# A change to a kernel

A Trainium2 kernel in raw Bass. Each change is traced through the code before it is run; then its result is given, and at the end why.

## The inputs

From the reference program:

~~~python
D_MODEL = 1024
BATCH = 1
SEQ = 512
DEPTH = 1
GLA_HEADS = 4
GLA_DK = 128
GLA_DV = 256
GLA_GATE_RANK = 16
GLA_TAU = 16.0
GLA_CHUNK = 64
NSA_HEADS = 8
NSA_GROUPS = 2
NSA_REP = NSA_HEADS // NSA_GROUPS
NSA_DH = 64
NSA_CMP_LEN = 32
NSA_CMP_STRIDE = 16
NSA_SLC_LEN = 64
NSA_N_SEL = 16
NSA_WINDOW = 512
NSA_Q_BLOCK = 128
D_FF = 2816
RMS_EPS = 1e-6
NEG = -1e30
GLA_QK_W = GLA_HEADS * GLA_DK
GLA_V_W = GLA_HEADS * GLA_DV
NSA_Q_W = NSA_HEADS * NSA_DH
NSA_KV_W = NSA_GROUPS * NSA_DH
NSA_GATE_W = NSA_HEADS * 3
IN_SPLITS = (GLA_QK_W, GLA_QK_W, GLA_V_W, GLA_V_W, GLA_GATE_RANK,
             NSA_Q_W, NSA_KV_W, NSA_KV_W, NSA_KV_W, NSA_KV_W, NSA_KV_W, NSA_KV_W,
             NSA_GATE_W, D_MODEL, D_MODEL)
IN_WIDTH = 4 * GLA_QK_W // 2 + 2 * GLA_V_W + GLA_GATE_RANK + NSA_Q_W + 6 * NSA_KV_W + NSA_GATE_W + 2 * D_MODEL
GRID_W = 64
D_MIX = D_MODEL
D_CONV = D_MIX // 2
D_ATTN = D_MIX - D_CONV
HEAD_DIM = 64
N_HEADS = D_ATTN // HEAD_DIM
CONV_WIDTH = 31
def setup_inputs(seed=0):
    out = dict(first_inputs(seed))
    for name, value in second_inputs(seed + 1).items():
        if name != "x":
            out[name + "_2"] = value
    return out
def setup_inputs(seed=0):
    import zlib
    import numpy as np
    out = dict(_drawn_inputs(seed))
    spreads = {}
    factors = {'nsa_cmp_pe_k': 8.0,
     'norm1_g_2': 8.0,
     'q_norm_g_2': 8.0,
     'k_norm_g_2': 8.0,
     'rpb_2': 8.0,
     'dw_bias_2': 20.001,
     'conv_ln_g_2': 29.197,
     'conv_ln_b_2': 31.276,
     'norm2_g_2': 5.865}
    for name, (base, spread) in spreads.items():
        noise = np.random.default_rng([zlib.crc32(name.encode()), seed]).standard_normal(out[name].shape)
        drawn = base * np.exp(spread * noise) if base else spread * noise
        out[name] = jnp.asarray(drawn.astype(out[name].dtype))
    for name, factor in factors.items():
        out[name] = (out[name] * factor).astype(out[name].dtype)
    return out
~~~

## The kernel

This version passes the check below. Parts that the changes do not touch are left out, as marked.

~~~python
import functools
from contextlib import ExitStack
import numpy as np
import concourse.bass as bass
from concourse import mybir
ALU = mybir.AluOpType
ACT = mybir.ActivationFunctionType
F32 = mybir.dt.float32
F32R = mybir.dt.float32r
I32 = mybir.dt.int32
AX = mybir.AxisListType
P = 128
S = 512
# ... lines 14 to 18 left out
EPS = 1e-6
NEG = -1e30
GH, DK, DV, RANK, TAU, CH = 4, 128, 256, 16, 16.0, 64
# ... lines 22 to 36 left out
GV, GQ, GK, MISC = 0, 8, 12, 16
# ... lines 38 to 46 left out
NBANK = 4
class Phase:
    def __init__(self, name, nt, k, c0, t0, b0):
        self.name, self.nt, self.k, self.c0, self.t0, self.b0 = name, nt, k, c0, t0, b0
# ... lines 51 to 87 left out
PV_COLS = [("g_mix_pre", KD), ("g_mix_post", KD), ("g_ffn_pre", KD), ("g_ffn_post", KD),
           ("g_norm1", KD), ("g_norm2", KD), ("b_alpha", GH), ("gla_g", DV // P),
# ... lines 90 to 96 left out
CT_COLS = [("ident", P), ("ones", P), ("sel", KD * NACH), ("reset", S), ("causal64", P), ("bias0", S), ("bias1", S),
# ... lines 98 to 103 left out
def constants():
# ... lines 105 to 110 left out
    put("ones", np.ones((P, P)))
# ... lines 112 to 137 left out
def two_blocks_kernel(nc, A):
    with ExitStack() as ctx:
# ... lines 140 to 142 left out
        def sem(name):
            if name not in sems:
                sems[name] = ctx.enter_context(nc.semaphore(name))
            return sems[name]
# ... lines 147 to 157 left out
        sq = sb("sq", [P, 2, S])
# ... lines 159 to 169 left out
        pj = sb("pj", [P, 35, S], F32, sc1)
# ... lines 171 to 186 left out
        with ExitStack() as gla:
            bT = sb("bT", [P, GH, S], F32, gla)
            qe = sb("qe", [P, S], F32, gla)
            ke = sb("ke", [P, S], F32, gla)
            kd = sb("kd", [P, S], F32, gla)
            kdS = sb("kdS", [P, TT, P], F32, gla)
            vS = sb("vS", [P, TT, DV], F32, gla)
            attnT = sb("attnT", [P, TT, P], F32, gla)
            st = sb("st", [P, NCH - 1, DV], F32, gla)
            dec = sb("dec", [P, NCH], F32, gla)
        with ExitStack() as nsa:
            sb("bT_kept", [P, GH, S], F32, nsa)
# ... lines 199 to 212 left out
        rs4 = [sq[:, 0, :], sq[:, 1, :], ssum[:], spare[:]]
        v_by_token = pj[:, GV:GV + 2 * TT, :].rearrange("p (t a) s -> p t (a s)", t=TT)
        sg = pj[:, 0:KD, :]
        sgn = pj[:, KD:2 * KD, :]
        zT = pj[:, KD:2 * KD, :]
# ... lines 218 to 245 left out
        B = [ctx.enter_context(nc.psum_tensor(f"bank{i}", [P, S], F32)) for i in range(8)]
# ... lines 247 to 255 left out
        ident, ones = cst("ident"), cst("ones")
# ... lines 257 to 279 left out
            if len(WINDOWS[j]) == 1:
                return gview_of(r)[:, 1 + br, i:i + 1, :]
            return gview_of(r)[:, 1 + br, i:last[1] + 1:last[1] - i, :] if last[0] == br else gview_of(r)[:, 1 + br:2 + last[0], i, :]
        def gview_of(r):
            return gates[:].rearrange("p i (g r b) -> p r b i g", g=NG, r=NR)[:, r]
        def upd_bank(c):
# ... lines 286 to 292 stand in the diff
        M_DONE = (1, 2, 4, 5)
        OG_ROOM = KD - sum(M_DRAIN)
        MBANK = (1, 7)
        SBANK, TBANK, OBANK = (2, 3), (0, 4), (5, 6)
        def over_slot(n):
            return keys[:, n - MISC, :]
        KX = {(0, 0, 0): over_slot(KCT), (0, 1, 0): over_slot(VCT), (0, 1, 1): over_slot(VST), (0, 0, 1): over_slot(KST),
              (1, 0, 0): over_slot(VWT), (1, 1, 0): keys_too[:], (1, 1, 1): over_slot(MISC), (1, 0, 1): over_slot(KWT)}
        KSRC = (pj[:, KST, :], pj[:, KWT, :])
# ... lines 302 to 311 left out
        def _(sp):
            def load(c_slot, c_wait, block0):
                if c_wait is not None:
                    sp.wait_ge(sem("w_lo"), c_wait)
                sp.dma_start(raw[:, c_slot, :], A["w"][:, bass.ds(block0 * P, CW)])\
# ... lines 317 to 352 left out
                sp.wait_ge(sem("bank_free"), NBANK + PH["dn2"].t0 + kt + 1)
# ... lines 354 to 356 left out
        def _(pool):
# ... lines 358 to 383 left out
            def head_root(h):
                pool.wait_ge(sem("gla_rs"), GH + h + 1)
                rs, t = rs4[h], nx[:]
                linked(pool.tensor_tensor(t, rs, rs, ALU.mult))
                linked(pool.tensor_tensor(t, t, bT[:, h, :], ALU.mult))
                linked(pool.tensor_scalar(t, t, -0.25, 0.75, ALU.mult, ALU.add))
                linked(pool.tensor_tensor(rs, rs, t, ALU.mult))
            def head_gated(h):
                for e in range(2):
                    o = pj[:, GQ + h if e == 0 else GK + h, :]
                    r_ = pj[:, GRR + 2 * h + e, :]
# ... lines 395 to 398 left out
            for h in range(GH):
                low((m + 2 * h) % 2, m + 2 * h + 1)
                head_gated(h)
                if h < GH - 1:
                    low((m + 2 * h + 1) % 2, m + 2 * h + 2)
                    head_root(h + 1)
            pool.wait_ge(sem("gla_fin"), 2 * GH)
            lows(m + 2 * GH - 1, PH["gu1"].c0 + 2)
# ... lines 407 to 410 left out
            def add_taps(t, n):
                for u in range(t, t + n):
                    pool.wait_ge(sem("conv_mul"), u + 1)
                    pool.wait_ge(sem("conv_add"), u + 1)
                    pool.tensor_tensor(yT[:, 3, :], yT[:, 3, :], tmp[:, u % 2, :], ALU.add)\
# ... lines 416 to 422 left out
        def _(act):
# ... lines 424 to 428 left out
                    act.wait_ge(sem("chunk_done"), used)
# ... lines 430 to 432 left out
                    act.wait_ge(sem("chunk_done"), it * p.nc4 + (p.c0 + j + 1))
# ... lines 434 to 437 left out
                act.wait_ge(sem("chunk_done"), it * p.nc4 + (p.c0 + j + 1))
# ... lines 439 to 442 left out
                act.wait_ge(sem("chunk_done"), it * per + (p.c0 + j + 1))
# ... lines 444 to 450 left out
                                act.wait_ge(sem("chunk_done"), it * p.nc4 + (p.c0 + q + 1))
# ... lines 452 to 472 left out
            def square(n, src, it=0, wait=None):
# ... lines 474 to 477 left out
                act.activation(sq[:, n % 2, :], src(), ACT.Square).then_inc(sem("sq_ready"), 1)
            def rsqrt(n, bank, width, summed, r=nr[:], guess=None):
                act.wait_ge(*summed)
                act.activation(r, bank, ACT.Ln, scale=1.0 / width, bias=vec("eps")).then_inc(sem("ln_ready"), 1)
                act.wait_ge(sem("ln_ready"), n)
                act.activation(r if guess is None else guess, r, ACT.Exp, scale=-0.5).then_inc(sem("nr_ready"), 1)
            def high_of_x(use, gain, ready=None, norm=None, beside=False, kts=range(KD)):
                for kt in kts:
                    if ready is not None:
                        act.wait_ge(sem(ready), kt + 1)
                    act.activation(aH[:, kt, :], xT[:, kt, :], ACT.Copy, scale=vec(gain, kt))\
# ... lines 489 to 500 left out
            def high_of_first(kt):
                act.wait_ge(sem(f"x_landed{kt if kt < 2 else kt // 2 * 2}"), 16)
                act.activation(aH[:, kt, :], xT[:, kt, :], ACT.Copy, scale=vec("g_mix_pre", kt)).then_inc(sem("h1_hi"), 1)
# ... lines 504 to 522 left out
            def group(p, base, tiles=4):
                for q in range(tiles * p.nc4 // 4):
                    ahead(p, base * p.nc4 // 4 + q)
# ... lines 526 to 552 left out
            group(p, 12)
# ... lines 554 to 561 left out
            def log_gate(h):
                act.wait_ge(sem("alpha_z"), h + 1)
                if h >= 2:
                    act.wait_ge(sem("b_ready"), h - 1)
                lnb = tmp[:, h % 2, :]
                act.activation(lnb, B[ALPHA_BANK[h]][:], ACT.Abs, bias=vec("b_alpha", h)).then_inc(sem("la_act"), 1)
                act.wait_ge(sem("la_act"), 3 * h + 1)
                act.activation(lnb, lnb, ACT.Exp, scale=-1.0).then_inc(sem("la_act"), 1)
                act.wait_ge(sem("la_act"), 3 * h + 2)
                act.activation(lnb, lnb, ACT.Ln, bias=1.0).then_inc(sem("la_act"), 1)
            log_gate(0)
            log_gate(1)
            group(p, 16, 2)
            act.wait_ge(sem("kin_ready"), 4)
            act.wait_ge(sem("v_S"), 2)
            high_of_keys(0)
            high_of_keys(1)
            group(p, 18, 2)
# ... lines 580 to 602 stand in the diff
                    act.activation(sq[:, e, :], B[e][:], ACT.Square).then_inc(sem("gla_sq"), 1)
            def queries(r):
# ... lines 605 to 617 stand in the diff
            def root_of_heads():
                act.wait_ge(sem("gla_head"), GH + 1)
                for h in range(GH):
                    act.activation(rs4[h], bT[:, h, :], ACT.Ln).then_inc(sem("gla_rs"), 1)
                for h in range(GH):
                    act.wait_ge(sem("gla_rs"), h + 1)
                    act.activation(rs4[h], rs4[h], ACT.Exp, scale=-0.5).then_inc(sem("gla_rs"), 1)
                act.preload_act_table_set("exp_and_others")
            def tanh_of_r(n):
                act.wait_ge(sem("bank_free"), NBANK + PH["mgn"].t0)
                if n >= 2:
                    act.wait_ge(sem("r_silu"), n - 1)
                act.activation(tmp[:, n % 2, :], pj[:, GRR + n, :], ACT.Tanh, scale=0.5).then_inc(sem("r_tanh"), 1)
            def probabilities(r, j):
                k = r * (PER_R - 1) + j - 1
                done = maxima_before(r, j)
                for g in range(NG):
                    for u, (_, _, cols) in enumerate(windows(j)):
# ... lines 636 to 638 left out
                        act.activation(p, p, ACT.Exp, scale=-1.0, bias=nmx[:, k % 2, u, g:g + 1],
                                       accum_out=rsum[:, k % 2, u, g:g + 1]).then_inc(sem("nsa_exp"), 1)
            def over_sums(r, j):
                k = r * (PER_R - 1) + j - 1
                act.wait_ge(sem("nsa_gsc"), k + 1)
                for g in range(NG):
                    for u, (_, _, cols) in enumerate(windows(j)):
                        p = pS[:, k % 2, g, cols]
                        act.activation(p, p, ACT.Copy, scale=gsc[:, k % 2, u, g:g + 1]).then_inc(sem("nsa_p"), 1)
            def heads_out(r):
                act.wait_ge(sem("nsa_pv"), (r + 1) * PER_R)
                act.activation(pj[:, NQ + r, :], B[OBANK[r % 2]][:], ACT.Copy).then_inc(sem("nsa_out"), 1)
            for s, (r, j) in enumerate(NSTEPS):
                if j == 0:
                    act.wait_ge(sem("cmp_sub"), r + 1)
                    act.activation(scS[:], scS[:], ACT.Exp, scale=2.0 ** -r).then_inc(sem("cmp_exp"), 1)
# ... lines 655 to 672 left out
            act.wait_ge(sem("gla_fin"), 2 * GH)
            act.wait_ge(sem("og_room"), 1)
            for kt in range(KD):
                if kt == OG_ROOM:
                    act.wait_ge(sem("chunk_done"), PH["mgn"].c0 + 2 * KD)
                act.activation(aH[:, kt, :], pj[:, GRR + kt, :], ACT.Copy).then_inc(sem("og_hi"), 1)
# ... lines 679 to 681 left out
                act.wait_ge(sem("bank_free"), NBANK + PH["mgn"].t0 + tiles)
                act.activation(dst, dst, ACT.Sigmoid).then_inc(sem("gates_mix"), 1)
            def gate_and_split():
                gate(sgn, 2 * KD)
                act.wait_ge(sem("nsa_out"), NR)
                for kt in range(KD // 2):
                    act.activation(onH[:, kt, :], pj[:, NQ + kt, :], ACT.Copy).then_inc(sem("on_hi"), 1)
            gemm(PH["pg"], mid=(lambda: gate(sg, KD), gate_and_split))
            def high_mix(it, t):
                act.wait_ge(sem("pn_mix"), it * 4 + (t + 1))
                act.activation(aH[:, bass.ds(it * 4 + t, 1), :], B[(PH["pn"].t0 + t) % NBANK][:].unsqueeze(1), ACT.Copy)\
# ... lines 693 to 706 left out
            def swiglu(p, before, norm, by_k=False):
                def silu(it, j):
                    act.wait_ge(sem("ff_gate"), it * 2 + (before + j + 1))
                    act.activation(sq[:, j, :], sq[:, j, :], ACT.Silu).then_inc(sem("ff_silu"), 1)
                def high_f(it, j):
                    act.wait_ge(sem("ff_f"), it * 2 + (before + j + 1))
                    act.activation(fH[:, bass.ds(it * 2 + j, 1), :], tmp[:, j, :].unsqueeze(1), ACT.Copy)\
# ... lines 714 to 754 left out
                act.wait_ge(sem("bank_free"), NBANK + p.t0 + t + 1)
# ... lines 756 to 759 left out
            def square_of_head(kind, pp):
# ... lines 761 to 764 left out
                act.activation(sq[:, "qk".index(kind), :], pk[:, slot_of(kind, pp), :], ACT.Square).then_inc(sem("qk_sq"), 1)
            def head_roots(pp):
# ... lines 767 to 769 left out
                act.activation(hroot, B[6][:, 0:4 * TT], ACT.Ln, scale=1.0 / DH, bias=vec("eps")).then_inc(sem("qk_ln"), 1)
                act.wait_ge(sem("qk_ln"), pp + 1)
                act.activation(hroot, hroot, ACT.Exp, scale=-0.5).then_inc(sem("qk_exp"), 1)
            def head_roots_wide(pp):
                act.wait_ge(sem("qk_root"), pp + 1)
                for of in range(2):
                    act.activation(hwide[:, of].rearrange("p t (h d) -> p t h d", h=2),
                                   hroot[:, 2 * TT * of:2 * TT * (of + 1)].rearrange("p (t h) -> p t h", h=2).unsqueeze(3)
                                   .to_broadcast([P, TT, 2, DH]),
                                   ACT.Copy, scale=(DH ** -0.5, 1.0)[of]).then_inc(sem("qk_wide"), 1)
            def probabilities(s):
                for hf in range(2):
                    act.wait_ge(sem("na_max"), 2 * s + hf + 1)
                    act.activation(p2[:, s % 3, hf, :], p2[:, s % 3, hf, :], ACT.Exp, scale=-1.0, bias=nm2[:, s, hf:hf + 1],
                                   accum_out=rs2[:, s, hf:hf + 1]).then_inc(sem("na_exp"), 1)
            def over_sums(s):
                act.wait_ge(sem("na_rec"), s + 1)
                for hf in range(2):
                    act.activation(p2[:, s % 3, hf, :], p2[:, s % 3, hf, :], ACT.Copy, scale=rs2[:, s, hf:hf + 1])\
# ... lines 789 to 795 left out
            def taps(u0, n):
                for u in range(u0, u0 + n):
                    act.wait_ge(sem("conv_add"), u)
                    act.activation(tmp[:, u % 2, :], up[:, 3, u:u + S], ACT.Copy, scale=pv[:, w + u:w + u + 1])\
# ... lines 800 to 810 left out
            for t in range(1, NT2):
# ... lines 812 to 835 left out
                if t == 4:
                    act.wait_ge(sem("conv_in"), 2)
                    act.activation(yT[:, 3, :], up[:, 3, 0:S], ACT.Identity, scale=pv[:, w:w + 1], bias=vec("dw_bias", 3))\
# ... lines 839 to 855 left out
            def tanh_of_conv(j):
                act.wait_ge(sem("conv_x"), j + 1)
                act.activation(sq[:, j % 2, :], yT[:, j, :], ACT.Tanh, scale=0.5).then_inc(sem("conv_tanh"), 1)
            def high_of_conv(j):
                act.wait_ge(sem("conv_silu"), j + 1)
                act.activation(aH[:, j, :], yT[:, j, :], ACT.Copy, scale=0.5).then_inc(sem("conv_hi"), 1)
# ... lines 862 to 890 left out
            def square_and_high(t):
                square(n5 + 4 + t, lambda: xT[:, t, :], wait=(sem("bank_free"), NBANK + q.t0 + t + 1))
                if t == 4:
                    act.wait_ge(sem("out2_conv"), 1)
                act.activation(aH[:, (t + 4) % KD, :], xT[:, t, :], ACT.Copy, scale=vec("g_norm2", t)).then_inc(sem("h4_hi"), 1)
# ... lines 896 to 909 left out
        def _(pe):
# ... lines 911 to 915 left out
                        pe.wait_ge(sem("bank_free"), it * 4 + (p.t0 + base + t + 1))
# ... lines 917 to 933 left out
                            mm.then_inc(sem("chunk_done"), 1)
# ... lines 935 to 950 left out
                        pe.wait_ge(sem("bank_free"), it * per + (NBANK + p.t0 + t - ago))
# ... lines 952 to 957 left out
                        mm.then_inc(sem("chunk_done"), 1)
                return mm
            def token_sums(out, src, start, stop):
                for t in range(TT):
                    mm = pe.matmul(out[:, t:t + 1], src[:, t * P:(t + 1) * P], ones[:, 0:1], start=start and t == 0, stop=stop,
                                   skip_group_check=True)
                return mm
            def total_with_last(used, bank):
# ... lines 966 to 968 left out
                token_sums(bank, sq[:, (used - 1) % 2, :], False, True).then_inc(sem("sum_ready"), 1)
            def idle_products(n):
                for _ in range(n):
                    pe.matmul(B[7][:], ones, ct[:, 0:S], start=True, stop=True, skip_group_check=True)
# ... lines 973 to 977 left out
            def total(used, bank):
                pe.wait_ge(sem("sq_used"), used)
                pe.matmul(bank[:], ones, ssum[:], start=True, stop=True).then_inc(sem("sum_ready"), 1)
# ... lines 981 to 985 left out
            def group(g, tiles=4, **kw):
                tile_products(p, 0, 4 * g, tiles, aH, aL, **kw)
            pe.wait_ge(sem("bank_free"), NBANK)
# ... lines 989 to 1008 left out
                    mm.then_inc(sem("chunk_done"), 1)
# ... lines 1010 to 1014 left out
                    pe.wait_ge(sem("bank_free"), NBANK + 1)
                tile_products(p, 0, t, 1, aH, aL, alone=B[in1_bank(t)], idle=True)
            group(2)
            pe.wait_ge(sem("ct_landed"), 48)
            pe.wait_ge(sem("bank_free"), NBANK + p.t0 + 8)
            for tile, bank, name in ((VST, B[4], "v_T"), (VWT, B[5], "v_T"), (MISC, B[6], "gate_T")):
                for t in range(TT):
                    mm = pe.transpose(bank[:, t * P:(t + 1) * P], pj[:, tile, t * P:(t + 1) * P], ident)
# ... lines 1023 to 1034 left out
                            pe.wait_ge(sem("bank_free"), p.t0 + 4 * g + t + 1)
# ... lines 1036 to 1040 left out
                        mm.then_inc(sem("chunk_done"), 1)
# ... lines 1042 to 1052 left out
            def log_gate(h):
                pe.matmul(B[ALPHA_BANK[h]][:], wa2[:, h * DK:(h + 1) * DK], pj[0:RANK, MISC, :], start=True, stop=True)\
                    .then_inc(sem("alpha_z"), 1)
            pe.wait_ge(sem("v_S"), 2)
            log_gate(0)
            log_gate(1)
# ... lines 1059 to 1061 left out
            pe.wait_ge(sem("b_ready"), 2)
# ... lines 1063 to 1067 left out
            group(5)
            log_gate(2)
            pe.wait_ge(sem("cmp_out"), 1 + NG)
            log_gate(3)
            group(6, 3)
            def head_of_gla(h, ago):
                at = [0]
                def gate_products():
                    n = R_UNITS[at[0]]
# ... lines 1077 to 1084 stand in the diff
                mm.then_inc(sem("gla_kdT"), 1)
                for t in range(TT):
                    c = slice(t * P, (t + 1) * P)
                    mm = pe.matmul(B[5][:, c], ke[:, c], qe[:, c], start=True, stop=True)
                mm.then_inc(sem("gla_s"), 1)
# ... lines 1090 to 1095 stand in the diff
                    r = slice((c % 2) * CH, (c % 2) * CH + CH)
                    pe.matmul(upd_bank(c), kdS[r, c // 2, :], vS[r, c // 2, :],
                              start=True, stop=True).then_inc(sem("gla_upd"), 1)
                gate_products()
                pe.wait_ge(sem("gla_att"), h + 1)
                pe.wait_ge(sem("gla_st"), h * (NCH - 1) + (NCH - 1))
                for e in range(2):
                    ec = slice(e * P, (e + 1) * P)
                    for t in range(TT):
                        pe.matmul(B[e][:, t * P:(t + 1) * P], vS[:, t, ec], attnT[:, t, :], start=True, stop=(t == 0),
                                  skip_group_check=True)
                        for c in (2 * t, 2 * t + 1):
                            if c:
                                cc = slice(c * CH, (c + 1) * CH)
                                mm = pe.matmul(B[e][:, cc], st[:, c - 1, ec], qe[:, cc], start=False, stop=True,
                                               skip_group_check=True)
# ... lines 1112 to 1118 stand in the diff
            vv = (vsS, vwS)
            rows = [slice(g * DH, (g + 1) * DH) for g in range(NG)]
            done = [0]
            def gate_products(n):
                for u in range(done[0], done[0] + n):
                    mm = beside(PH["mgn"], u // (4 * KD), 4, MBANK, (u % (4 * KD),), 1)
                    if u == 4 * KD * NR - sum(M_DRAIN) - 1:
                        mm.then_inc(sem("og_room"), 1)
                done[0] += n
# ... lines 1128 to 1179 left out
            pe.wait_ge(sem("bank_free"), NBANK + PH["mgn"].t0)
            for s in range(len(NSTEPS) + 2):
                if s == 0:
                    pe.wait_ge(sem("gla_raw"), GH)
                    gate_products(M_UNITS[0] - 1)
                    scores(0, 0, 0)
                    gate_products(1)
                elif s < len(NSTEPS):
                    scores(s, *NSTEPS[s])
                    if s == 1:
                        pe.wait_ge(sem("gla_head"), GH + 1)
                    gate_products((M_LAST if NSTEPS[s][0] == NR - 1 else M_UNITS)[NSTEPS[s][1]])
                elif s == len(NSTEPS):
                    gate_products(M_DRAIN[0])
# ... lines 1194 to 1197 left out
                if s == len(NSTEPS):
                    gate_products(M_DRAIN[1])
# ... lines 1200 to 1216 left out
                        pe.wait_ge(sem("bank_free"), p.t0 + t + 1)
# ... lines 1218 to 1223 left out
                    mm.then_inc(sem("chunk_done"), 1)
            for t in range(4, 8):
                if t == 6:
                    pe.wait_ge(sem("bank_free"), NBANK + p.t0 + 1)
# ... lines 1228 to 1237 left out
            def add_up(k):
                pe.wait_ge(sem("sq_ready"), 4 * KD + k + 1)
                pe.matmul(B[6][:], ones, sq[:, k % 2, :], start=(k == 0), stop=(k == KD - 1),
# ... lines 1241 to 1246 left out
            def head_sums(pp):
# ... lines 1248 to 1250 left out
                for of in range(2):
                    for t in range(TT):
                        c = 2 * (of * TT + t)
                        mm = pe.matmul(B[6][:, c:c + 2], sq[:, of, t * P:(t + 1) * P], cst("sel")[:, 0:2], start=True, stop=True,
# ... lines 1255 to 1271 left out
                    pe.wait_ge(sem("bank_free"), NBANK + PH["in2"].t0 + IN2.index(("v", pp)) + 1)
# ... lines 1273 to 1324 left out
            pe.wait_ge(sem("bank_free"), p.t0 + 1)
# ... lines 1326 to 1341 left out
            pe.wait_ge(sem("bank_free"), p.t0 + 2)
# ... lines 1343 to 1345 left out
            low_products(range(KD - 3, KD)).then_inc(sem("chunk_done"), 1)
# ... lines 1347 to 1350 left out
            mm.then_inc(sem("chunk_done"), 1)
            for t in range(2, NT2):
                if t >= 4:
                    pe.wait_ge(sem("bank_free"), NBANK + p.t0 + max(t - 1, 1))
                pe.wait_ge(sem("w_lo"), p.c0 + t + 1)
                for k in range(KD):
# ... lines 1357 to 1365 left out
                    if k == 4 and t == NT2 - 1:
                        pe.wait_ge(sem("ln_add"), 3)
                        pe.wait_ge(sem("conv_out"), 3)
                        pe.matmul(B[7][:], ones, ssum[:], start=True, stop=True).then_inc(sem("sum_ready"), 1)
# ... lines 1370 to 1378 left out
                mm.then_inc(sem("chunk_done"), 1)
            p = PH["out2"]
            seen = set()
            for n, (t, k) in enumerate(OUT2):
# ... lines 1383 to 1404 left out
                        pe.wait_ge(sem("bank_free"), NBANK + p.t0 - 1)
# ... lines 1406 to 1411 left out
                        pe.wait_ge(sem("bank_free"), NBANK + p.t0)
# ... lines 1413 to 1438 left out
                seen.add(t)
                if n % CB == CB - 1:
                    mm.then_inc(sem("chunk_done"), 1)
# ... lines 1442 to 1448 left out
        def _(dve):
# ... lines 1450 to 1455 left out
            dve.memset(nr[:, 0:1], 0.0).then_inc(sem("bank_free"), NBANK)
            for name, n in (("gla_head", 1), ("conv_add", 2), ("ff_fL", 2)):
                dve.sem_inc(sem(name), n)
            def newton(n, guess=nr):
# ... lines 1460 to 1463 left out
                link(dve.scalar_tensor_tensor(r, t, 1.5, guess[:], ALU.add, ALU.mult))
# ... lines 1465 to 1468 left out
            def add_square(n, it=0):
                dve.wait_ge(sem("sq_ready"), it * 4 + (n + 1))
                dve.wait_ge(sem("sq_used"), it * 4 + n)
                dve.tensor_tensor(ssum[:], ssum[:], sq[:, n % 2, :], ALU.add).then_inc(sem("sq_used"), 1)
            def norm(n, bank, guess=nr):
                dve.wait_ge(sem("ln_ready"), n)
                link(dve.tensor_scalar(nx[:], bank[:], 1.0 / D, EPS, ALU.mult, ALU.add))
                newton(n, guess)
            def token_root(n, bank, width, guess=root):
                dve.wait_ge(sem("ln_ready"), n)
                link(dve.tensor_scalar(root_x, narrow(bank), 1.0 / width, EPS, ALU.mult, ALU.add))
# ... lines 1480 to 1482 left out
                dve.scalar_tensor_tensor(root, root_t, 1.5, guess, ALU.add, ALU.mult).then_inc(sem("root_ready"), 1)
# ... lines 1484 to 1495 left out
                        dve.wait_ge(sem("chunk_done"), it * p.nc4 + (p.c0 + p.last_chunk(t)))
                        write(it, t, B[(p.t0 + t) % NBANK])
            def normed_to(dst):
                def write(it, t, bank):
                    dve.tensor_tensor(dst[:, bass.ds(it * 4 + t, 1), :], bank[:].unsqueeze(1), nr[:].unsqueeze(1), ALU.mult)\
                        .then_inc(sem("bank_free"), 1)
                return write
            def copy_and_square(p, dst, u):
                def write(it, t, bank):
                    dve.wait_ge(sem("sq_ready"), it * 4 + (u * KD + t + 1))
                    dve.tensor_scalar(dst[:, bass.ds(it * 4 + t, 1), :], bank[:].unsqueeze(1), 1.0, None, ALU.mult)\
                        .then_inc(sem("bank_free"), 1)
# ... lines 1508 to 1511 left out
                    dve.tensor_copy(dst[:, t, :], B[(p.t0 + t) % NBANK][:]).then_inc(sem("bank_free"), 1)
# ... lines 1513 to 1519 left out
            def add_first_squares(a, b):
                for n in range(a, b):
                    dve.wait_ge(sem("sq_ready"), n + 1)
                    dve.wait_ge(sem("sq_used"), n)
                    if n:
                        dve.tensor_tensor(ssum[:], ssum[:], B[6 + n % 2][:], ALU.add).then_inc(sem("sq_used"), 1)
# ... lines 1526 to 1538 left out
            def group(g, tiles=4, first=0):
                for t in range(4 * g + first, 4 * g + first + tiles):
                    dve.wait_ge(sem("chunk_done"), p.c0 + t + 1)
                    slot = t + IN1_FIRST if t < IN1_EARLY else t - IN1_EARLY
                    dve.tensor_tensor(pj[:, slot, :], B[(p.t0 + t) % NBANK][:], nr[:], ALU.mult)\
                        .then_inc(sem("bank_free"), 1)
            for t in range(8):
                dve.wait_ge(sem("chunk_done"), max(t + 1, 4))
                dve.tensor_tensor(pj[:, IN1_FIRST + t, :], B[in1_bank(t)][:], nr[:], ALU.mult).then_inc(sem("bank_free"), 1)
            dve.wait_ge(sem("bank_free"), NBANK + p.t0 + 8)
            for i, (tile, pe_name) in enumerate(((KCT, "pe_k"), (VCT, "pe_v"))):
                for a in range(CL // CST):
                    src = pj[:, tile, a * CST:a * CST + NCMP * CST].rearrange("p (n b) -> p b n", b=CST)
                    pos = pv[:, PV_AT[pe_name] + a * CST:PV_AT[pe_name] + (a + 1) * CST].unsqueeze(2)\
                        .to_broadcast([P, CST, NCMP])
                    dve.tensor_tensor(kin[i][:, a * CST:(a + 1) * CST, :], src, pos, ALU.add).then_inc(sem("kin_ready"), 1)
            group(2)
# ... lines 1556 to 1562 left out
                dve.wait_ge(sem("chunk_done"), p.c0 + 4 * g + 4)
                for t in range(TT):
                    dve.tensor_scalar(v_by_token[:, t, (g - 3) * S:(g - 2) * S], B[(p.t0 + 4 * g + t) % NBANK][:], root[:, t:t + 1],
                                      None, ALU.mult).then_inc(sem("bank_free"), 1)
            values_by_token(3)
            dve.wait_ge(sem("ct_landed"), 48)
            def log_gate(h):
                dve.wait_ge(sem("la_act"), 3 * h + 3)
                link(dve.tensor_scalar(bT[:, h, :], B[ALPHA_BANK[h]][:], vec("b_alpha", h), 0.0, ALU.add, ALU.min))
                link(dve.tensor_tensor(bT[:, h, :], bT[:, h, :], tmp[:, h % 2, :], ALU.subtract))
                dve.tensor_tensor_scan(bT[:, h, :], cst("reset"), bT[:, h, :], 0.0, ALU.mult, ALU.add)\
                    .then_inc(sem("b_ready"), 1)
            log_gate(0)
            log_gate(1)
            dve.memset(attnT[:], 0.0).then_inc(sem("attn_zero"), 1)
            values_by_token(4)
            def low_of_keys(br):
                for g in (1, 0):
                    rows, other = group_rows[g], group_rows[1 - g]
                    dve.wait_ge(sem("keys_hi"), 4 * br + 4)
                    if g == 0:
                        dve.wait_ge(sem("keys_lo"), 4 * br + 2)
                    for half in (other, rows):
                        dve.tensor_tensor(KX[br, g, 1][half], KSRC[br][rows], KX[br, g, 0][rows].bitcast(F32), ALU.subtract)\
                            .then_inc(sem("keys_lo"), 1)
                        if g == 0 and half is other:
                            dve.wait_ge(sem("keys_lo"), 4 * br + 3)
            low_of_keys(0)
# ... lines 1591 to 1596 left out
                    .then_inc(sem("cmp_out"), 1)
            dve.wait_ge(sem("cmp_out"), 1)
            for g, rows in enumerate(group_rows):
                for half in (rows, group_rows[1 - g]):
                    dve.tensor_copy(kcx[half, g, 0:NCP], kcT[rows, :]).then_inc(sem("keys_c"), 1)
                dve.wait_ge(sem("keys_c"), 4 * g + 2)
# ... lines 1603 to 1643 stand in the diff
                    if c == 0:
                        dve.tensor_copy(st[:, 0, :], u).then_inc(sem("gla_st"), 1)
                    else:
# ... lines 1647 to 1665 stand in the diff
                    dve.wait_ge(sem("nsa_qhi"), r * NG + g + 1)
                    dve.scalar_tensor_tensor(qst[group_rows[1 - g], r % 2, g, :], pj[rows, NQ + r, :], DH ** -0.5 * 2.0 ** r,
                                             qst[rows, r % 2, g, :].bitcast(F32), ALU.mult, ALU.subtract).then_inc(sem("nsa_qlo"), 1)
            low_of_queries(0)
            dve.wait_ge(sem("gates_ready"), 1)
            gview = gates[:].rearrange("p i (g r b) -> p r b i g", g=NG, r=NR)
            gcmp = gates[:].rearrange("p i (g r b) -> p b i g r", g=NG, r=NR)[:, 0]
            dve.tensor_tensor(gcmp, gcmp, maskc[:, :, :, 0:1].to_broadcast([P, TT, NG, NR]), ALU.mult).then_inc(sem("gates_valid"), 1)
            def compressed(r):
                for g in range(NG):
# ... lines 1676 to 1679 left out
                    dve.tensor_tensor(scS[:, :, g, :], parts[:, 0], biasc[:, :, g, :], ALU.add).then_inc(sem("cmp_half"), 1)
                    dve.wait_ge(sem("cmp_half"), r * NG + g + 1)
                    dve.tensor_tensor(scS[:, :, g, :], parts[:, 1], scS[:, :, g, :], ALU.add).then_inc(sem("nsa_max"), 1)
# ... lines 1683 to 1687 left out
            def compressed_over_sums(r):
                dve.wait_ge(sem("cmp_exp"), r + 1)
                dve.tensor_reduce(csum[:], scS[:], AX.X, ALU.add).then_inc(sem("cmp_dve"), 1)
# ... lines 1691 to 1698 left out
            def masked_max(r, j):
# ... lines 1700 to 1702 left out
                for g in range(NG):
                    dve.wait_ge(sem("nsa_s"), (r * PER_R + j) * NG + g + 1)
                    for u, (_, i, cols) in enumerate(windows(j)):
                        dve.tensor_tensor_reduce(out=pS[:, k % 2, g, cols], in0=B[SBANK[g]][:, cols], in1=biasg[g][:, S - (i + 1) * P:S],
                                                 scale=-2.0 ** -r, scalar=3e38, op0=ALU.add, op1=ALU.min,
# ... lines 1708 to 1725 left out
            def gate_out(r, t):
                if r * 4 + t == KD:
                    dve.wait_ge(sem("gla_fin"), 2 * GH)
                beside(PH["mgn"], r, 4, t, B[MBANK[t % 2]], 0)
            for s, (r, j) in enumerate(NSTEPS):
# ... lines 1731 to 1746 left out
                for n in SILU_AT.get(s, ()):
                    dve.wait_ge(sem("r_tanh"), n + 1)
                    dve.scalar_tensor_tensor(pj[:, GRR + n, :], tmp[:, n % 2, :], 1.0, pj[:, GRR + n, :], ALU.add, ALU.mult)\
                        .then_inc(sem("r_silu"), 1)
            copied(*NSTEPS[-1])
            dve.wait_ge(sem("gla_fin"), 2 * GH)
            low_of("og", lambda kt: pj[:, GRR + kt, :], range(KD))
            gate_out(NR - 1, 3)
            dve.wait_ge(sem("gates_mix"), 1)
            def times_gate(it, t, bank):
                s_ = sg[:, bass.ds(it * 4 + t, 1), :]
                dve.tensor_tensor(s_, bank[:], s_, ALU.mult).then_inc(sem("bank_free"), 1)
            evict(PH["pg"], times_gate, 0, 1)
            for kt in range(KD // 2):
                dve.wait_ge(sem("on_hi"), kt + 1)
                dve.tensor_tensor(onL[:, kt, :], pj[:, NQ + kt, :], onH[:, kt, :].bitcast(F32), ALU.subtract)\
# ... lines 1763 to 1767 left out
            def add_gated(t):
                p = PH["pn"]
                dve.wait_ge(sem("chunk_done"), p.c0 + t // 4 * p.nc4 + p.last_chunk(t % 4))
                dve.tensor_tensor(mix_bank(t), mix_bank(t), sgn[:, t, :], ALU.mult).then_inc(sem("pn_mul"), 1)
                dve.wait_ge(sem("pn_mul"), t + 1)
                dve.tensor_tensor(mix_bank(t), mix_bank(t), sg[:, t, :], ALU.add).then_inc(sem("pn_mix"), 1)
            def low_of_mix(t):
                dve.wait_ge(sem("mix1_hi"), t + 1)
                dve.tensor_tensor(aL[:, t, :], mix_bank(t), aH[:, t, :].bitcast(F32), ALU.subtract).then_inc(sem("bank_free"), 1)
# ... lines 1777 to 1783 left out
            def residual_and_low(src, gain, name, use, next_gain, spread, lows_last=False):
                dve.wait_ge(sem("root_spread"), spread)
                for kt in range(KD):
# ... lines 1787 to 1789 left out
                    dve.tensor_tensor(xT[:, kt, :], xT[:, kt, :], tmp[:, kt % 2, :], ALU.add).then_inc(sem(name), 1)
# ... lines 1791 to 1800 left out
            def swiglu_pair(p, before, it, j, gate_bank, up_bank, gate_done, up_done):
                dve.wait_ge(sem("chunk_done"), it * 4 + (p.c0 + gate_done))
                dve.wait_ge(sem("ff_fL"), it * 2 + (before + j + 1))
                dve.tensor_tensor(sq[:, j, :], gate_bank[:], nr[:], ALU.mult).then_inc(sem("bank_free"), 1)
                dve.wait_ge(sem("bank_free"), it * 4 + (NBANK + p.t0 + 2 * j + 1))
                dve.sem_inc(sem("ff_gate"), 1)
                dve.wait_ge(sem("chunk_done"), it * 4 + (p.c0 + up_done))
                dve.tensor_tensor(tmp[:, j, :], up_bank[:], nr[:], ALU.mult).then_inc(sem("bank_free"), 1)
                dve.wait_ge(sem("bank_free"), it * 4 + (NBANK + p.t0 + 2 * j + 2))
                dve.wait_ge(sem("ff_silu"), it * 2 + (before + j + 1))
                dve.tensor_tensor(tmp[:, j, :], tmp[:, j, :], sq[:, j, :], ALU.mult).then_inc(sem("ff_f"), 1)
                dve.wait_ge(sem("ff_fH"), it * 2 + (before + j + 1))
                dve.tensor_tensor(fL[:, bass.ds(it * 2 + j, 1), :], tmp[:, j, :].unsqueeze(1),
                                  fH[:, bass.ds(it * 2 + j, 1), :].bitcast(F32), ALU.subtract)\
# ... lines 1815 to 1836 left out
                dve.wait_ge(sem("chunk_done"), p.c0 + t + 1)
# ... lines 1838 to 1841 left out
                    dve.tensor_tensor(dst, bank, nr[:], ALU.mult).then_inc(sem("bank_free"), 1)
# ... lines 1843 to 1849 left out
                                  nrc[:].rearrange("p (c r) -> p c r", r=GR), ALU.mult).then_inc(sem("bank_free"), 1)
# ... lines 1851 to 1855 left out
            def taps(n):
                for _ in range(n):
# ... lines 1858 to 1860 left out
                    if u == 0:
# ... lines 1862 to 1864 left out
                        dve.tensor_scalar(B[7][:], up[:, c, 0:S], pv[:, w:w + 1], vec("dw_bias", c), ALU.mult, ALU.add)\
                            .then_inc(sem("conv_step"), 1)
                    else:
                        dve.wait_ge(sem("conv_step"), steps[0])
                        dve.scalar_tensor_tensor(B[7][:], up[:, c, u:u + S], pv[:, w + u:w + u + 1], B[7][:],
                                                 ALU.mult, ALU.add).then_inc(sem("conv_step"), 1)
                    steps[0] += 1
            def masked_max(s):
# ... lines 1873 to 1877 left out
                for hf in range(2):
# ... lines 1879 to 1882 left out
                    dve.tensor_tensor_reduce(out=p2[:, s % 3, hf, :], in0=src, in1=bmk[:, (0, 1, 1, 2)[i], 2 * pp + hf, :],
                                             scale=-1.0, scalar=3e38, op0=ALU.add, op1=ALU.min, accum_out=nm2[:, s, hf:hf + 1])\
# ... lines 1885 to 1893 left out
            def head_roots(pp):
                r, x, t = hroot, hroot_x, hroot_t
                dve.wait_ge(sem("qk_ln"), pp + 1)
                link(dve.tensor_scalar(x, B[6][:, 0:4 * TT], 1.0 / DH, EPS, ALU.mult, ALU.add))
# ... lines 1898 to 1900 left out
                dve.scalar_tensor_tensor(r, t, 1.5, r, ALU.add, ALU.mult).then_inc(sem("qk_root"), 1)
# ... lines 1902 to 1910 left out
            for t in range(1, NT2):
# ... lines 1912 to 1933 left out
                if t == 15:
                    dve.wait_ge(sem("conv_out"), 2)
                    dve.wait_ge(sem("sum_ready"), 4)
                    dve.tensor_tensor(ssum[:], yT[:, 0, :], yT[:, 1, :], ALU.add).then_inc(sem("ln_add"), 1)
# ... lines 1938 to 1940 left out
                if t == NT2 - 2:
                    dve.wait_ge(sem("conv_step"), 3 * TAPS)
                    dve.wait_ge(sem("ln_add"), 1)
                    dve.tensor_tensor(ssum[:], B[7][:], ssum[:], ALU.add).then_inc(sem("ln_add"), 1)
                    dve.wait_ge(sem("ln_add"), 2)
                    dve.wait_ge(sem("conv_add"), TAPS + 1)
                    dve.tensor_tensor(ssum[:], ssum[:], yT[:, 3, :], ALU.add).then_inc(sem("ln_add"), 1)
# ... lines 1948 to 1952 left out
            for j in range(4):
                dve.scalar_tensor_tensor(yT[:, j, :], B[7][:], -1.0 / S, yT[:, j, :], ALU.mult, ALU.add)\
# ... lines 1955 to 1957 left out
            dve.tensor_tensor(ssum[:], sq[:, 0, :], sq[:, 1, :], ALU.add).then_inc(sem("sq_used"), 2)
# ... lines 1959 to 1968 left out
            def scaled(j):
# ... lines 1970 to 1972 left out
                dve.tensor_scalar(yT[:, j, :], yT[:, j, :], vec("ln_b", j), None, ALU.add).then_inc(sem("conv_x"), 1)
            def silu_of_conv(j):
                dve.wait_ge(sem("conv_tanh"), j + 1)
                dve.scalar_tensor_tensor(yT[:, j, :], sq[:, j % 2, :], 1.0, yT[:, j, :], ALU.add, ALU.mult)\
# ... lines 1977 to 2015 left out
            def add_attended(t):
# ... lines 2017 to 2019 left out
                    dve.wait_ge(sem("chunk_done"), p.c0 + {3: 5, 5: 6, 6: 7, 7: 8}[t])
                dve.tensor_tensor(xT[:, t, :], B[OUT2_BANK[t]][:], xT[:, t, :], ALU.add).then_inc(sem("bank_free"), 1)
# ... lines 2022 to 2042 left out
            for t in range(KD):
                dve.wait_ge(sem("chunk_done"), p.c0 + (t // 4) * p.nc4 + p.last_chunk(t % 4))
                dve.tensor_tensor(xT[:, t, :], B[(p.t0 + t) % NBANK][:], xT[:, t, :], ALU.add).then_inc(sem("bank_free"), 1)
def lay_out(inputs):
# ... lines 2047 to 2054 left out
    at = np.cumsum([0, GH * DK, GH * DK, GH * DV, GH * DV, RANK, NH * DH] + 6 * [NG * DH] + [gw, D, D])
# ... lines 2056 to 2081 left out
    pvs = {"g_mix_pre": cols(f["norm_mix_pre"]), "g_mix_post": cols(f["norm_mix_post"]),
# ... lines 2083 to 2089 left out
           "eps": np.full((P, 1), EPS, np.float32)}
# ... lines 2091 to 2110 left out
~~~

## The check

Each version is built for the chip and then run in the instruction-level simulator with its race detector on. The run must end, and the outputs must be finite and agree with the reference within bounds. A version can fail by a data race, a semaphore race, a deadlock, NaN or inf, wrong values, a read of memory that it has not written, or a refusal by the build. The simulator fills memory that was never written with NaN and refuses most reads of bytes that still belong to an earlier tile.

## Change 1, to the kernel above

~~~diff
--- before.py
+++ after.py
@@ -286,7 +286,7 @@
             half = (c // 2) % 2
             return (B[6], B[7], B[4], B[2])[2 * (c // 4) + c % 2][:, half * DV:(half + 1) * DV]
         ALPHA_BANK = (4, 5, 4, 6)
-        R_UNITS = (7, 1, 5, 3)
+        R_UNITS = (3, 5, 8)
         M_UNITS = (4, 4, 8, 4, 6, 6)
         M_LAST = (4, 4, 8, 4, 5, 4)
         M_DRAIN = (1, 2)
@@ -580,23 +580,25 @@
             group(p, 20)
             log_gate(2)
             log_gate(3)
-            group(p, 24, 2)
-            act.wait_ge(sem("bank_free"), NBANK + p.t0 + 24)
-            act.wait_ge(sem("b_ready"), GH)
-            def factors_of_gla(h):
+            def key_factors(h):
                 bh = bT[:, bass.ds(h, 1), :]
-                act.wait_ge(sem("gla_head"), h + 1)
+                act.activation(ke[:], bh, ACT.Exp, scale=-1 / TAU).then_inc(sem("gla_exp"), 1)
+                act.wait_ge(sem("gla_dif"), h + 1)
+                act.activation(kd[:], kd[:], ACT.Exp, scale=1 / TAU).then_inc(sem("gla_exp"), 1)
+            def query_factors(h):
+                bh = bT[:, bass.ds(h, 1), :]
                 act.activation(qe[:], bh, ACT.Exp, scale=1 / TAU).then_inc(sem("gla_exp"), 1)
-                act.activation(ke[:], bh, ACT.Exp, scale=-1 / TAU).then_inc(sem("gla_exp"), 1)
                 act.activation(dec[:], bT[:, bass.ds(h, 1), CH - 1::CH], ACT.Exp, scale=1 / TAU)\
                     .then_inc(sem("gla_exp"), 1)
-                act.wait_ge(sem("gla_dif"), h + 1)
-                act.activation(kd[:], kd[:], ACT.Exp, scale=1 / TAU).then_inc(sem("gla_exp"), 1)
+            def values_of_gla(h):
                 act.activation(vS[:], v_by_token[:, :, bass.ds(h * DV, DV)], ACT.Copy).then_inc(sem("gla_vS"), 1)
-            def head_of_gla(h):
+            def head_of_gla(h, more):
                 act.wait_ge(sem("gla_kdT"), h + 1)
                 act.activation(kdS[:], B[4][:].rearrange("p (t e) -> p t e", t=TT), ACT.Copy)\
                     .then_inc(sem("gla_kdS"), 1)
+                if more:
+                    act.wait_ge(sem("gla_s"), h + 1)
+                    key_factors(h + 1)
                 ahead_beside(PH["r"], 0, h, 2)
                 for e in range(2):
                     act.wait_ge(sem("gla_o"), h * 2 + (e + 1))
@@ -605,13 +607,18 @@
                 for g, rows in enumerate(group_rows):
                     act.activation(qst[rows, r % 2, g, :], pj[rows, NQ + r, :], ACT.Copy, scale=DH ** -0.5 * 2.0 ** r)\
                         .then_inc(sem("nsa_qhi"), 1)
-            factors_of_gla(0)
-            group(p, 26, 1)
+            act.wait_ge(sem("b_ready"), 1)
+            key_factors(0)
+            query_factors(0)
+            group(p, 24, 1)
+            values_of_gla(0)
+            group(p, 25, 2)
             with act.Fori(0, GH - 1) as h:
-                head_of_gla(h)
+                head_of_gla(h, True)
+                query_factors(h + 1)
+                values_of_gla(h + 1)
                 ahead_beside(PH["r"], 1, h, 2)
-                factors_of_gla(h + 1)
-            head_of_gla(GH - 1)
+            head_of_gla(GH - 1, False)
             queries(0)
             act.wait_ge(sem("nsa_qlo"), 1)
             ahead_beside(PH["r"], 1, GH - 1, 2)
@@ -1077,8 +1084,6 @@
                     first = sum(R_UNITS[:at[0]])
                     beside(PH["r"], h, 2, (3,), range(first, first + n), ago if first == 0 else 0)
                     at[0] += 1
-                gate_products()
-                pe.wait_ge(sem("gla_head"), h + 1)
                 pe.wait_ge(sem("gla_qk"), h * 3 + 3)
                 for t in range(TT):
                     mm = pe.transpose(B[4][:, t * P:(t + 1) * P], kd[:, t * P:(t + 1) * P], ident)
@@ -1090,6 +1095,7 @@
                 gate_products()
                 pe.wait_ge(sem("gla_vS"), h + 1)
                 pe.wait_ge(sem("gla_kdS"), h + 1)
+                pe.wait_ge(sem("gla_head"), h + 1)
                 if ago:
                     pe.wait_ge(sem("bank_free"), NBANK + PH["r"].t0)
                 for c in range(NCH - 1):
@@ -1112,7 +1118,7 @@
                     mm.then_inc(sem("gla_o"), 1)
                 gate_products()
                 pe.wait_ge(sem("gla_sqs"), h + 1)
-                pe.matmul(B[4][:], ones, sq[:, 0, :], start=True, stop=True).then_inc(sem("gla_ms"), 1)
+                pe.matmul(B[2][:], ones, sq[:, 0, :], start=True, stop=True).then_inc(sem("gla_ms"), 1)
             head_of_gla(0, 3)
             with pe.Fori(1, GH) as h:
                 head_of_gla(h, 0)
@@ -1603,41 +1609,49 @@
                 for half in (rows, group_rows[1 - g]):
                     dve.tensor_tensor(kcx[half, g, NCP:], kcT[rows, :], kcx[rows, g, 0:NCP].bitcast(F32), ALU.subtract)\
                         .then_inc(sem("keys_c"), 1)
-            group(5)
-            log_gate(2)
-            log_gate(3)
-            group(6, 1)
-            low_of_keys(1)
-            group(6, 1, 1)
-            dve.wait_ge(sem("bank_free"), NBANK + p.t0 + 24)
-            dve.wait_ge(sem("b_ready"), GH)
             def beside(p, it, per, t, bank, first):
                 dve.wait_ge(sem("chunk_done"), it * per + (p.c0 + t + 1))
                 dve.tensor_tensor(pj[:, bass.ds(it * per + (first + t), 1), :], bank[:].unsqueeze(1), nr[:].unsqueeze(1), ALU.mult)\
                     .then_inc(sem("bank_free"), 1)
             def gate_tile(h, t):
                 beside(PH["r"], h, 2, t, B[3], GRR)
-            def factors_of_gla(h):
+            def differences(h):
                 bh = bT[:, bass.ds(h, 1), :].rearrange("p o (n c) -> p (o n) c", c=CH)
                 dve.tensor_tensor(kd[:].rearrange("p (n c) -> p n c", c=CH),
                                   bh[:, :, CH - 1:CH].to_broadcast([P, NCH, CH]), bh, ALU.subtract)\
                     .then_inc(sem("gla_dif"), 1)
+            def keys_of_gla(h):
+                dve.wait_ge(sem("gla_exp"), h * 4 + 1)
+                dve.tensor_tensor(ke[:], pj[:, bass.ds(h + GK, 1), :], ke[:], ALU.mult).then_inc(sem("gla_qk"), 1)
+                dve.wait_ge(sem("gla_exp"), h * 4 + 2)
+                dve.tensor_tensor(kd[:], pj[:, bass.ds(h + GK, 1), :], kd[:], ALU.mult).then_inc(sem("gla_qk"), 1)
+            def queries_of_gla(h):
                 dve.wait_ge(sem("gla_exp"), h * 4 + 3)
                 dve.scalar_tensor_tensor(qe[:], pj[:, bass.ds(h + GQ, 1), :], DK ** -0.5, qe[:], ALU.mult, ALU.mult)\
                     .then_inc(sem("gla_qk"), 1)
-                dve.tensor_tensor(ke[:], pj[:, bass.ds(h + GK, 1), :], ke[:], ALU.mult).then_inc(sem("gla_qk"), 1)
-                dve.wait_ge(sem("gla_exp"), h * 4 + 4)
-                dve.tensor_tensor(kd[:], pj[:, bass.ds(h + GK, 1), :], kd[:], ALU.mult).then_inc(sem("gla_qk"), 1)
-            factors_of_gla(0)
-            group(6, 1, 2)
+            group(5)
+            dve.wait_ge(sem("b_ready"), 1)
+            differences(0)
+            log_gate(2)
+            log_gate(3)
+            group(6, 1)
+            dve.wait_ge(sem("bank_free"), NBANK + p.t0 + 25)
+            keys_of_gla(0)
+            queries_of_gla(0)
+            low_of_keys(1)
+            group(6, 2, 1)
+            dve.wait_ge(sem("b_ready"), GH)
             dve.wait_ge(sem("bank_free"), NBANK + PH["r"].t0)
             dve.wait_ge(sem("attn_zero"), 1)
-            def head_of_gla(h):
+            def head_of_gla(h, more):
                 dve.wait_ge(sem("gla_s"), h + 1)
                 dve.sem_inc(sem("dve_held"), 1)
                 dve.copy_predicated(attnT[:], cst("causal64").bitcast(I32).unsqueeze(1).to_broadcast([P, TT, P]),
                                     B[5][:].rearrange("p (t c) -> p t c", t=TT)).then_inc(sem("gla_att"), 1)
-                gate_tile(h, 0)
+                if more:
+                    dve.wait_ge(sem("gla_kdT"), h + 1)
+                    differences(h + 1)
+                dve.wait_ge(sem("gla_exp"), h * 4 + 4)
                 for c in range(NCH - 1):
                     u = upd_bank(c)
                     dve.wait_ge(sem("gla_upd"), h * (NCH - 1) + min(NCH - 1, 4 * (c // 4) + 3 + c % 2))
@@ -1647,19 +1661,23 @@
                         dve.wait_ge(sem("gla_st"), h * (NCH - 1) + c)
                         dve.scalar_tensor_tensor(st[:, c, :], st[:, c - 1, :], dec[:, c:c + 1], u, ALU.mult, ALU.add)\
                             .then_inc(sem("gla_st"), 1)
+                if more:
+                    keys_of_gla(h + 1)
+                gate_tile(h, 0)
                 dve.wait_ge(sem("gla_sq"), h * 2 + 2)
                 dve.tensor_tensor(sq[:, 0, :], sq[:, 0, :], sq[:, 1, :], ALU.add).then_inc(sem("gla_sqs"), 1)
+                if more:
+                    queries_of_gla(h + 1)
                 dve.wait_ge(sem("gla_qk"), h * 3 + 3)
                 dve.tensor_scalar(pj[:, bass.ds(h + GQ, 1), :], B[0][:].unsqueeze(1), vec("gla_g", 0), None, ALU.mult)
                 dve.tensor_scalar(pj[:, bass.ds(h + GK, 1), :], B[1][:].unsqueeze(1), vec("gla_g", 1), None, ALU.mult).then_inc(sem("gla_raw"), 1)
                 gate_tile(h, 1)
                 dve.wait_ge(sem("gla_ms"), h + 1)
-                dve.tensor_scalar(bT[:, bass.ds(h, 1), :], B[4][:], 1.0 / DV, EPS, ALU.mult, ALU.add)\
+                dve.tensor_scalar(bT[:, bass.ds(h, 1), :], B[2][:], 1.0 / DV, EPS, ALU.mult, ALU.add)\
                     .then_inc(sem("gla_head"), 1)
             with dve.Fori(0, GH - 1) as h:
-                head_of_gla(h)
-                factors_of_gla(h + 1)
-            head_of_gla(GH - 1)
+                head_of_gla(h, True)
+            head_of_gla(GH - 1, False)
             dve.wait_ge(sem("gla_head"), GH + 1)
             def low_of_queries(r):
                 for g, rows in enumerate(group_rows):
~~~

### Trace

1. The diff, hunk by hunk.
- `R_UNITS` goes from four entries to (3, 5, 8), still 16 units; bank 3.
- ACT: `factors_of_gla` splits into `key_factors` (ke, kd), `query_factors` (qe, dec) and `values_of_gla` (vS). The waits on `bank_free` 24, `b_ready` GH and `gla_head` go. `head_of_gla` gains a `gla_s` wait and the next head's key factors.
- ACT driver: `b_ready` 1, then factors, then `group` 24 and 25..26.
- PE: the leading `gate_products()` and `gla_head` wait leave; the `gla_head` wait returns before the `upd` products. The mean-square product moves from B[4] to B[2].
- DVE: `differences`, `keys_of_gla` and `queries_of_gla` are split and placed earlier; `low_of_keys(1)` moves after them; `gate_tile(h, 0)` moves behind the state chain; the root input is read from B[2].

2. Counts of `gla_exp`. ACT issues ke, kd, qe, dec, giving 4h+1, 4h+2, 4h+3, 4h+4. DVE waits 4h+1 for ke, 4h+2 for kd, 4h+3 for qe, and 4h+4 before the first use of `dec`. For h=0 these are 1, 2, 3, 4; for h=2, 9..12; for h=3, 13..16. `gla_qk` counts ke 3h+1, kd 3h+2, qe 3h+3, and PE waits 3h+3 before touching any of them. Counts agree.

3. Units. `gate_products()` is now called three times per head: after `gla_s`, after the updates, after the outputs. Ranges are 0..2, 3..7, 8..15. Tile 0 ends in the second call and tile 1 starts in the third. Tile 1 needs B[3] evicted by `gate_tile(h, 0)`; step 6 tests that for a cycle. `at[0]` reaches 3 only after the last call; the indices used, 0 to 2, are within the tuple.

4. First head. Can `keys_of_gla(0)` read a projection not yet written? Slot `GK` = 12. Slots 0..7 take tiles from groups 3 and 4, slots 8..11 take group 5, so slot 12 is tile 24. DVE runs `group(6, 1)` and waits `bank_free` at `NBANK + p.t0 + 25`, which covers tile 24. `queries_of_gla(0)` needs slot 8, tile 20, from `group(5)`. The later keys, slots 13 and 14, are evicted by `group(6, 2, 1)` and followed by a wait on `NBANK + PH["r"].t0`; slot 15 is among the early tiles.
 `values_of_gla(0)` lost its `bank_free` wait. ACT has passed `gla_dif` 1, an increment by a DVE instruction behind `values_by_token(4)` and `group(5)` in the DVE queue. The Trainium skill's PSUM page calls the VectorE queue strict FIFO, and the kernel itself covers an unsignalled first `tensor_scalar` with the `gla_raw` of the next. Closed.

5. bT without `b_ready` GH on ACT. Head 0: `b_ready` 1. Head 1: ACT `log_gate(3)` already waited `b_ready` >= h-1 = 2. Heads 2 and 3: ACT waits `gla_s` h+1, reached only after PE saw DVE products; by head 1's factors those were issued behind DVE's `b_ready` GH wait. DVE's `differences(0)` has its own `b_ready` 1, and `differences(h+1)` is behind GH. The end of head h overwrites only bT[h], after DVE waited `gla_exp` 4h+4, so ACT has read it.

6. Does the ring of waits close? Middle trip, h=1. PE waits `gla_qk` 6, transposes (`gla_kdT` 2), scores (`gla_s` 2), then 3 gate units. ACT copies kdS, waits `gla_s` 2, writes ke, waits `gla_dif` 3. DVE after `gla_s` 2 does the mask copy, waits `gla_kdT` 2, issues `differences(2)` giving `gla_dif` 3. PE needs `gla_vS` 2 (issued before ACT entered the head), `gla_kdS` 2 and `gla_head` 2 (end of head 0), does the updates and finishes tile 0. DVE runs the state chain, `keys_of_gla(2)` on `gla_exp` 9 and 10 (already coming from ACT), and `gate_tile(1, 0)`. PE does the outputs, then tile 1 once bank 3 is free. ACT's `ahead_beside(…, 0, …)` needs only tile 0; then the squares. DVE adds them (`gla_sqs` 2), then waits `gla_exp` 11, which ACT issues right after the squares. PE emits `gla_ms`; DVE emits `gla_head` 3. ACT's second `ahead_beside` waits tile 1, which needs nothing later from ACT in the visible order. No cycle. Which weight chunk each `ahead_beside` prepares is left out; its position relative to PE tiles is hardly changed.
 Last trip, h=3: `more` is False, so no h+1 index reaches 4.

7. Overwrites of the shared factors.
- ke of h+1: PE's last reader is the score product, `gla_s` h+1, awaited by ACT.
- kd of h+1: PE's transposes, `gla_kdT` h+1, awaited by DVE; ACT's exp follows `gla_dif`.
- qe, dec, vS of h+1: ACT has passed `gla_o` 2h+2. PE issued that after waiting all `gla_st`, so dec is no longer read, and the update and output products are done; matmuls complete in order per the Trainium skill's TensorE page.
- attnT and B[5]: `gla_att` and `gla_s` still order them.
 Each has a closing wait.

8. PSUM banks without the early `gla_head` wait. B[4] in head h+1: the transposes overwrite update results, but PE passed all `gla_st` of head h, and the root input no longer sits there. B[4] in head 0: log gates 0 and 2 read it before DVE reaches `queries_of_gla(0)`, and PE waits `gla_qk` 3. B[2]: update c=5 (index 2*1+1 = 3) is consumed before `gla_st` completes, so the sum product may replace it. The next c=5 write waits `gla_head` h+2, after DVE's read. B[0] and B[1]: outputs of h+1 are behind that same wait, so the `gla_raw` reads are done. In head 0, B[2], B[0] and B[1] wait for `bank_free` at `NBANK + PH["r"].t0`.

9. After the last head, B[2] is also `SBANK[0]`. PE at s=0 waits only `gla_raw` GH, which precedes DVE's read of B[2], then calls `scores(0, 0, 0)`; `gla_head` GH+1 is awaited at s=1. Could scores overwrite B[2] too soon? The body of `scores` is left out. Its queries come from `qst`, whose low halves are written by `low_of_queries(0)`, and DVE issues those only after `dve.wait_ge(sem("gla_head"), GH + 1)`. Any correct wait for the query lows therefore orders the scores after the B[2] read. The gate units before it use bank 1, from `MBANK`. This closes as far as the printed lines go.

10. Moved `low_of_keys(1)`. It writes `over_slot(MISC)`, whose slot PE's log gates read. It still follows DVE `log_gate(3)`. Does the earlier kd, ke or qe write hit an aliased compression buffer? The views are partly left out. ACT's writes follow `alpha_z` 4, behind PE's `cmp_out` 1+NG wait; DVE's kd write follows `group(5)`, whose chunks come after the earlier PE products. No printed line shows a conflict.

11. Operands keep their former shapes and engines; the B[2] read is one PSUM tensor input. No allocation grows.

12. Weighing: every moved factor has a wait, and no cycle appears. The riskiest new access is the B[2] root read against the first NSA scores, closed through `gla_head` GH+1 before `low_of_queries(0)`. The residual risk is in the hidden wait of `scores` and hidden aliases. The forecast is a pass.

Verdict before the run: it passes the check (chance of passing: 85 in 100).

### Result

The version passed the check.

## Why change 1 passed

A near version failed with a data race:

~~~text
RaceCondition: Single-core race (core 0)
READ(pj) without proper synchronization with prior op WRITE(pj) which is DVE instruction #85, but this READ is only synchronized with DVE instructions through #83.
Prior Instruction I-8669 : DVE TensorTensor wait:S[chunk_done]>=25 out=[dt.float32@pj_set+6144:[[17920, 128], [1, 512]]] in=[dt.float32@bank0_set:[[512, 128], [1, 512]], dt.float32@nr_set:[[512, 128], [1, 512]]] op=AluOpType.mult  update:S[bank_free]++1
[cut]
~~~

From that version to this one:

~~~diff
--- before.py
+++ after.py
@@ -1636,5 +1636,5 @@
             log_gate(3)
             group(6, 1)
-            dve.wait_ge(sem("bank_free"), NBANK + p.t0 + 24)
+            dve.wait_ge(sem("bank_free"), NBANK + p.t0 + 25)
             keys_of_gla(0)
             queries_of_gla(0)
~~~

The easiest break is the first key product. `keys_of_gla(0)` reads `pj` slot `GK` = 12, which is tile 24, evicted by `group(6, 1)`. `bank_free` starts at `NBANK` and gains one per evicted tile, so tile 24 (counted from 0) is complete only at `NBANK + p.t0 + 25`.

The near version waited for 24, which stops at tile 23. Its message names this writer: `S[chunk_done]>=25`, output `pj_set+6144` (6144 / 512 = 12), bank 0, DVE #85, with the read synchronised only through #83. The reader is not named; it is very likely the `ke` product of `keys_of_gla(0)`. The only line that differs is that wait, now 25.

The earlier passing kernel also waited for 24. There `low_of_keys(1)` stood between the eviction and the product, with waits on `keys_lo` 6 and 7. DVE instructions queued behind tile 24's eviction raise those counts. This change moves `low_of_keys(1)` after the products.

The deciding rule comes from the message and the Trainium skill's VectorE page: queue order does not make a same-engine read-after-write safe. The other moved reads and overwrites have the waits traced in steps 4 to 10.

The trace in hindsight. The forecast was right. Step 4 decided it: slot 12 is tile 24, and 25 covers it. The near version's race confirms that exact count. The DVE wait on `gla_head` GH+1 that step 9 quotes is among the printed lines, in the last hunk of the diff. `low_of_queries(0)` is queued on DVE behind that wait, and the wait behind the `B[2]` read. The last step ranked the `B[2]` read against the first scores as riskiest, while the near run shows how narrow step 4's margin was: one count. Step 4 did not note that `low_of_keys(1)` had supplied the order before. Steps 6, 9 and 10 rested partly on left-out lines: the chunk waits in `ahead_beside`, the body of `scores`, and the aliased buffers. The pass settles those doubts for the simulator only; the chip was not run.

To carry over. When a block with its own semaphore waits is moved from between a VectorE write and a later VectorE read, recount the remaining wait: where the semaphore gains one per tile in tile order and no other wait or explicit drain covers the write, for tile t counted from 0, it must reach the starting count plus t + 1.
